# A change to a kernel

A Trainium2 kernel in Tile. Each change is traced through the code before it is run; then its result is given, and at the end why.

## The inputs

From the reference program:

~~~python
D_MODEL = 2048
BATCH = 1
SEQ = 512
DEPTH = 1
CHUNK = 64
PLE_DIM = 256
EPS = 1e-6
ATT_HEAD_DIM = 64
ATT_WIDTH = D_MODEL // 2
ATT_HEADS = ATT_WIDTH // ATT_HEAD_DIM
BAND_CHUNKS = 9
MAX_REL_DIST = 256
GLA_HEADS = 4
GLA_WIDTH = D_MODEL // 2
GLA_DV = GLA_WIDTH // GLA_HEADS
GLA_KEY_WIDTH = GLA_WIDTH // 2
GLA_DK = GLA_KEY_WIDTH // GLA_HEADS
GLA_GATE_RANK = 16
GLA_GATE_TAU = 16.0
MIX_WIDTH = ATT_WIDTH + GLA_WIDTH
IN_SPLITS = (ATT_WIDTH, ATT_WIDTH, ATT_WIDTH,
             GLA_KEY_WIDTH, GLA_KEY_WIDTH,
             GLA_WIDTH, GLA_WIDTH,
             GLA_GATE_RANK)
IN_PROJ_WIDTH = sum(IN_SPLITS)
D_FF = 5632
CONV_WIDTH = 3
kernel_name = "hybrid_chunked_attn_gla_convffn_ple"
_drawn_inputs = setup_inputs
def setup_inputs(seed: int = 0) -> dict:
    key = jax.random.key(seed)
    ks = jax.random.split(key, 20)
    f32 = jnp.float32
    def nrm(k, shape, scale):
        return jax.random.normal(k, shape, f32) * scale
    def gain(k, shape):
        return 1.0 + 0.05 * jax.random.normal(k, shape, f32)
    return {
        "x": nrm(ks[0], (BATCH, SEQ, D_MODEL), 1.0),
        "p": nrm(ks[1], (DEPTH, BATCH, SEQ, PLE_DIM), 1.0),
        "norm_mix_w": gain(ks[2], (DEPTH, D_MODEL)),
        "w_in": nrm(ks[3], (DEPTH, D_MODEL, IN_PROJ_WIDTH), D_MODEL ** -0.5),
        "att_rel_bias": nrm(ks[4], (DEPTH, ATT_HEADS, 2 * MAX_REL_DIST + 1), 0.3),
        "w_gla_gate_up": nrm(ks[5], (DEPTH, GLA_GATE_RANK, GLA_KEY_WIDTH), GLA_GATE_RANK ** -0.5),
        "b_gla_gate": nrm(ks[6], (DEPTH, GLA_KEY_WIDTH), 0.5),
        "gla_norm_w": gain(ks[7], (DEPTH, GLA_DV)),
        "w_out": nrm(ks[8], (DEPTH, MIX_WIDTH, D_MODEL), MIX_WIDTH ** -0.5),
        "norm_ffn_w": gain(ks[9], (DEPTH, D_MODEL)),
        "w_ffn_up": nrm(ks[10], (DEPTH, D_MODEL, 2 * D_FF), D_MODEL ** -0.5),
        "w_ffn_conv": nrm(ks[11], (DEPTH, CONV_WIDTH, 2 * D_FF), CONV_WIDTH ** -0.5),
        "b_ffn_conv": nrm(ks[12], (DEPTH, 2 * D_FF), 0.02),
        "w_ffn_down": nrm(ks[13], (DEPTH, D_FF, D_MODEL), D_FF ** -0.5),
        "norm_ple_w": gain(ks[14], (DEPTH, D_MODEL)),
        "w_ple_gate": nrm(ks[15], (DEPTH, D_MODEL, D_MODEL), D_MODEL ** -0.5),
        "w_ple_proj": nrm(ks[16], (DEPTH, PLE_DIM, D_MODEL), PLE_DIM ** -0.5),
        "final_norm_w": gain(ks[17], (D_MODEL,)),
    }
def setup_inputs(seed=0):
    import zlib
    import numpy as np
    out = dict(_drawn_inputs(seed))
    spreads = {}
    factors = {'gla_norm_w': 2.707, 'b_ffn_conv': 4.21, 'norm_ple_w': 21.289, 'att_rel_bias': 3.219}
    for name, (base, spread) in spreads.items():
        noise = np.random.default_rng([zlib.crc32(name.encode()), seed]).standard_normal(out[name].shape)
        drawn = base * np.exp(spread * noise) if base else spread * noise
        out[name] = __import__('jax').numpy.asarray(drawn.astype(out[name].dtype))
    for name, factor in factors.items():
        out[name] = (out[name] * factor).astype(out[name].dtype)
    return out
~~~

## The kernel

This version passes the check below. Parts that the changes do not touch are left out, as marked.

~~~python
from contextlib import ExitStack
import concourse.bass as bass
import concourse.tile as tile
from concourse import mybir
from concourse.masks import make_identity
from concourse._compat import with_exitstack
F32 = mybir.dt.float32
F32R = mybir.dt.float32r
I32 = mybir.dt.int32
AF = mybir.ActivationFunctionType
ALU = mybir.AluOpType
P = 128
T = 512
D = 2048
KD = D // P
CHUNK = 64
NCH = T // CHUNK
TT = T // P
EPS = 1e-6
DFF = 5632
FB = DFF // P
CHUNKS = (16, 14, 14)
TAU = 16.0
NEG = -1.0e30
OPS = ("R11", "R21", "R22", "N1", "T3", "N2", "T4")
PRODUCTS = {"P1": ("L11", "R11", "A"), "P2": ("L12", "R21", "B"), "P6": ("S2", "N2", "A"), "P5": ("S1", "N1", "C"),
# ... lines 27 to 36 stand in the diff
    PSUM = bass.MemoryType.PSUM
    cp = ctx.enter_context(tc.tile_pool(name="const", bufs=1))
    tp = ctx.enter_context(tc.tile_pool(name="tmp", bufs=2))
    pg = ctx.enter_context(tc.tile_pool(name="pages", bufs=1))
    dp = ctx.enter_context(tc.tile_pool(name="dram", bufs=1, space=bass.MemoryType.DRAM))
    hctx = ExitStack()
    hp = hctx.enter_context(tc.tile_pool(name="h", bufs=1))
    pctx = ExitStack()
    pm = pctx.enter_context(tc.tile_pool(name="pm", bufs=4, space=PSUM))
    pa = pctx.enter_context(tc.tile_pool(name="pa", bufs=4, space=PSUM))
    class InOrder:
        def __init__(self, engine):
            self.engine, self.on = engine, False
# ... lines 50 to 57 left out
    vec, act, ten = InOrder(nc.vector), InOrder(nc.scalar), InOrder(nc.tensor)
    ident = cp.tile([P, P], F32, name="ident")
    make_identity(nc, ident)
    ones = cp.tile([P, P], F32, name="ones")
    nc.gpsimd.memset(ones, 1.0)
    epst = cp.tile([P, 1], F32, name="epst")
    nc.gpsimd.memset(epst, EPS)
    warm = cp.tile([P, 1], F32, name="warm")
    nc.scalar.activation(warm, ones[:, 0:1], AF.Copy)
    pw = pa.tile([P, T], F32, tag="aux", name="pw")
    for _ in range(11):
        nc.tensor.matmul(pw[:, :P], ones, ones, start=True, stop=True)
    acc = cp.tile([P, T], F32, name="acc")
    rb = cp.tile([P, T], F32, name="rb")
# ... lines 72 to 74 left out
    def page(ring, name, dt=F32, shape=(P, 1024)):
# ... lines 76 to 79 left out
        return page_pool(tag).tile(list(shape), dt, tag=tag, name=name)
    late = []
    def page_pool(tag):
        return late[0] if tag in LATE else pg
# ... lines 84 to 86 left out
    def psum_aux(name):
        return aux[0](name)
    def wtile(src, name, parts=1, between=None):
# ... lines 90 to 105 left out
    def proj(po, srcs, acts, name, order=None):
        nk = len(acts)
        order = list(order or range(nk))
        per = 8
        tiles = {}
        for i, kt in enumerate(order):
            h = kt // per
            if h not in tiles:
                tiles[h] = srcs[h] if isinstance(srcs[h], tuple) else wtile(srcs[h], f"{name}_{h}")
# ... lines 115 to 117 left out
    def split(dst, src):
        nc.scalar.activation(dst[:, 0, :], src, AF.Copy)
        nc.vector.tensor_tensor(dst[:, 1, :], src, dst[:, 0, :].bitcast(F32), ALU.subtract)
    def split_scaled(dst, src, col):
        nc.scalar.activation(dst[:, 0, :], src, AF.Copy, scale=col)
        nc.vector.scalar_tensor_tensor(dst[:, 1, :], src, col, dst[:, 0, :].bitcast(F32), ALU.mult, ALU.subtract)
    def sq_acc(src, first, cl=slice(0, T)):
        if first:
            act.activation(acc[:, cl], src, AF.Square)
        else:
            s = tp.tile([P, T], F32, tag="sq", name="sq")[:, cl]
            act.activation(s, src, AF.Square)
            vec.tensor_tensor(acc[:, cl], acc[:, cl], s, ALU.add)
    def rstd_tok(parts, n, dst):
        nt = parts[0].shape[1] // P
        ms = psum_aux("ms")
        for t in range(nt):
            for i, sumsq in enumerate(parts):
                ten.matmul(ms[:, t:t + 1], sumsq[:, t * P:(t + 1) * P], ones[:, 0:1],
                                 start=i == 0, stop=i == len(parts) - 1)
        w = tp.tile([P, 3 * TT], F32, tag="tok", name="tok")
        a, y, t = w[:, 0:nt], w[:, TT:TT + nt], w[:, 2 * TT:2 * TT + nt]
        vec.tensor_scalar(a, ms[:, 0:nt], 1.0 / n, EPS, ALU.mult, ALU.add)
        act.activation(y, a, AF.Sqrt)
        vec.reciprocal(y, y)
        vec.tensor_tensor(t, y, y, ALU.mult)
        vec.scalar_tensor_tensor(t, t, -0.5, a, ALU.mult, ALU.mult)
        vec.scalar_tensor_tensor(dst, t, 1.5, y, ALU.add, ALU.mult)
    def rstd_bc(rt):
        nt = rt.shape[1]
        dg = tp.tile([P, T], F32, tag="dg", name="dg", bufs=1)
        for t in range(nt):
            vec.tensor_scalar(dg[:, t * P:(t + 1) * P], ident, rt[:, t:t + 1], None, ALU.mult)
        pb = psum_aux("pb")[:, :nt * P]
        ten.matmul(pb, ones, dg[:, :nt * P], start=True, stop=True)
        return pb
    def rstd_wide(sumsq, n, dst):
        c = sumsq.shape[1]
        ms = psum_aux("msw")[:, :c]
        ten.matmul(ms, ones, sumsq, start=True, stop=True)
        act.activation(dst, ms, AF.Ln, scale=1.0 / n, bias=epst)
        a = tp.tile([P, T], F32, tag="nwa", name="nwa", bufs=1)[:, :c]
        t = tp.tile([P, T], F32, tag="dg", name="nwt", bufs=1)[:, :c]
        vec.tensor_scalar(a, ms, 1.0 / n, EPS, ALU.mult, ALU.add)
        act.activation(dst, dst, AF.Exp, scale=-0.5)
        vec.tensor_tensor(t, dst, dst, ALU.mult)
        vec.scalar_tensor_tensor(t, t, -0.5, a, ALU.mult, ALU.mult)
        vec.scalar_tensor_tensor(dst, t, 1.5, dst, ALU.add, ALU.mult)
    def slot(i, name, dt=F32R):
        return hp.tile([P, 2, T], dt, tag=f"h{i}", name=name)
    pairs = [pg.tile([P, 2, T], F32, tag=t, name=f"pair_{t}") for t in PAIR_TAGS]
# ... lines 169 to 174 left out
    h1 = []
    def load_input(kt):
        if kt == 0:
            nc.sync.dma_start(cols, A["cols"])
        xt = xslot(kt, f"x0_{kt}")
        nc.sync.dma_start(xt, A["x"][kt])
        h = slot(kt, f"h1_{kt}")
        split_scaled(h, xt, nmix[:, kt:kt + 1])
        h1.append(h)
        return xt
    def vproj(src, V, start=False):
        for c in range(2):
            ps = [psum_mm(f"v{c}_{t}") for t in range(TT)]
            for kp in range(KD // 2):
                first = start and c == 0
                xs = []
# ... lines 191 to 200 left out
                for j in range(2):
                    kt = 2 * kp + j
                    wh = hi[:, j * T:(j + 1) * T]
                    wl = lo[:, j * T:(j + 1) * T]
# ... lines 205 to 218 left out
        r = tp.tile([P, T], F32, tag="sq", name="r")
# ... lines 220 to 222 left out
    with ExitStack() as mix:
        vp = mix.enter_context(tc.tile_pool(name="v", bufs=1, side="right"))
        with ExitStack() as gctx:
# ... lines 226 to 256 left out
            def gt(name, tag, bufs=1, cols=T):
                return gp.tile([P, cols], F32, tag=tag, name=name, bufs=bufs)
            def gla_proj(hd):
# ... lines 260 to 272 left out
                last = cs3[:, :, CHUNK - 1:CHUNK]
# ... lines 274 to 304 left out
            def gla_core(hd, eb, en, dd, dec2):
# ... lines 306 to 324 left out
                at = attn_t[hd % 2]
# ... lines 326 to 329 left out
                for t in range(TT - 1):
                    pu = psum_aux("pu")[:, 0:256]
                    nc.tensor.matmul(pu, kT[:, t * P:(t + 1) * P], V[:, t, hd * 256:(hd + 1) * 256], start=True, stop=True)
                    S[t + 1] = gt(f"S{t + 1}", f"S{t + 1}", 1, 256)
                    if t == 0:
                        nc.vector.tensor_copy(S[1], pu)
                    else:
                        d = 2 * NCH + t
                        nc.vector.scalar_tensor_tensor(S[t + 1], S[t], dec2[:, d:d + 1], pu, ALU.mult, ALU.add)
                o = []
                s2 = gt("s2", "s2")
                for vb in range(2):
                    po = psum_aux("po")
                    for t in range(TT):
                        sl = slice(t * P, (t + 1) * P)
                        c0 = hd * 256 + vb * P
                        nc.tensor.matmul(po[:, sl], V[:, t, c0:c0 + P], at[:, sl], start=True, stop=t == 0)
                        if t > 0:
                            nc.tensor.matmul(po[:, sl], S[t][:, vb * P:(vb + 1) * P], eb2[:, sl], start=False, stop=True)
                    ov = xslot(8 + 2 * hd + vb, f"o{hd}_{vb}")
                    nc.vector.tensor_copy(ov, po)
                    if vb == 0:
                        nc.scalar.activation(s2, ov, AF.Square)
                    else:
                        s3 = tp.tile([P, T], F32, tag="sq", name="s3")
                        nc.scalar.activation(s3, ov, AF.Square)
                        nc.vector.tensor_tensor(s2, s2, s3, ALU.add)
                    o.append(ov)
                rg = gt("rg", "rg")
                rstd_wide(s2, 256, rg)
                for vb in range(2):
                    nc.vector.scalar_tensor_tensor(o[vb], o[vb], gnw[:, vb:vb + 1], rg, ALU.mult, ALU.mult)
                    onorm.append(o[vb])
            st = gla_proj(0)
            for hd in range(1, 4):
                nxt = gla_proj(hd)
                gla_core(hd - 1, *st)
                st = nxt
            gate_block(0)
            gate_block(1)
            gla_core(3, *st)
        Va = vp.tile([P, TT, 1024], F32, tag="V", name="Va")
        ya = []
        with ExitStack() as actx:
            ap = actx.enter_context(tc.tile_pool(name="att", bufs=1, side="right"))
            def att_q(b):
                pq = psum_mm("pqa")
                proj(pq, [A["w_blk"][b, i] for i in range(2)], h1, f"wqa{b}")
                qf = ap.tile([P, T], F32, tag="qkf", name="qf")
                nc.vector.scalar_tensor_tensor(qf, pq, 0.125, rb, ALU.mult, ALU.mult)
                Q = [ap.tile([P, T], F32R, tag=f"Q{s}", name=f"Q{s}") for s in range(2)]
                for s in range(2):
                    a, z = s * 64, 64 - s * 64
                    nc.scalar.activation(Q[s][a:a + 64], qf[a:a + 64], AF.Copy)
                    nc.vector.tensor_tensor(Q[s][z:z + 64], qf[a:a + 64], Q[s][a:a + 64].bitcast(F32), ALU.subtract)
# ... lines 385 to 436 left out
            def att_out(b, PT):
                py = psum_aux("py")
                for kt in range(TT):
                    for s in range(2):
                        c0 = (2 * b + s) * 64
# ... lines 442 to 463 left out
    late.append(ctx.enter_context(tc.tile_pool(name="late", bufs=1, side="right", reuse_waits="tile")))
    shim = late[0].tile([P, 240], F32, tag="shim", name="shim")
    nc.gpsimd.memset(shim, 0.0)
    xa = ctx.enter_context(tc.tile_pool(name="xa", bufs=1, side="right", reuse_waits="tile"))
    def scratch(name, shape):
        return dp.tile(list(shape), F32, name=name)
# ... lines 470 to 475 left out
    def store_pair(xd, k, a, b, parts=None):
        t = page("x", "tp").rearrange("p (o t) -> p o t", o=4)
        a0, a1, b0, b1 = a[:, 0:256], a[:, 256:512], b[:, 0:256], b[:, 256:512]
# ... lines 479 to 496 left out
    ps_ = xtile("N2", 1, "ps").rearrange("p h (k t) -> p k h t", k=2)
# ... lines 498 to 508 left out
    xb.append(ctx.enter_context(tc.tile_pool(name="xb", bufs=1, reuse_waits="tile")))
    pad = xb[0].tile([P, 8], F32, tag="pad", name="pad")
    nc.gpsimd.memset(pad, 0.0)
    nc.sync.dma_start(cw, A["conv"])
    ppd = scratch("ppd", (8, 2, P, T))
    for m4 in range(4):
        hi, lo = wtile(A["w_ple_proj"][m4], f"wpp{m4}")
        for i in range(0, 4, 2):
            o = xtile(("R22", "T4")[i // 2], 0, "pp", F32)[:, 0, :].rearrange("p (s t) -> p s t", s=2)
            for s in range(2):
                m = 4 * m4 + i + s
                pp = psum_mm("pp")
                for k in range(2):
                    c0 = ((i + s) * 2 + k) * P
                    mm3(pp, hi[:, c0:c0 + P], lo[:, c0:c0 + P], ps_[:, k], k == 0, k == 1)
                nc.scalar.activation(o[:, s, :], pp, AF.Copy)
                nc.sync.dma_start(ppd[m % 8, m // 8], o[:, s, :])
    pctx.close()
    pp_ = ctx.enter_context(tc.tile_pool(name="banks", bufs=1, space=PSUM, reuse_waits="tile"))
    nbank = [0]
    def aux_bank(name):
        nbank[0] += 1
# ... lines 531 to 547 stand in the diff
            self.x[op, g] = t
            nc.sync.dma_start(t[:, 1, :w].bitcast(F32), self.xd[op, g][:, :w])
        def split(self, op, g):
            w = self.n[g] * 256
            t = self.x[op, g]
            raw = t[:, 1, :w]
# ... lines 554 to 594 stand in the diff
            if name[0] == "L":
                nc.sync.dma_start(t, src(name))
            else:
                nc.sync.dma_start(t, src("L21"))
                nc.gpsimd.dma_start(t, src("L22" if name == "S1" else "L11"), accum_op=ALU.add)
    def used(unit, name):
        unit.uses[name] -= 1
        if unit.uses[name] == 0:
            free.append(unit.tag[name])
            issue()
    def make(unit, name):
        if name not in unit.made:
            return
        unit.made.discard(name)
# ... lines 609 to 616 stand in the diff
                unit.made.discard("S3")
                nc.gpsimd.dma_start(w("L21"), w("L11"), accum_op=ALU.add)
# ... lines 619 to 626 stand in the diff
            make(unit, "S1")
            if "S3" in unit.made or unit.sums == "dve":
                vec.tensor_tensor(w("L21"), w("L21"), w("L11"), ALU.add)
                used(unit, "L11")
        else:
            vec.tensor_tensor(w("S2"), w("S2"), w("L12"), ALU.add)
            used(unit, "L12")
    def prep(i):
        if i >= len(steps):
            return
        unit, prod = steps[i]
# ... lines 638 to 650 stand in the diff
        act.activation(hi[:, :n], raw[:, :n], AF.Copy)
# ... lines 652 to 670 stand in the diff
            kw = {} if fresh else {"skip_group_check": True}
            ten.matmul(t, hi[:, w], x[:, 0, c], start=fresh and k == 0, stop=False, **kw)
# ... lines 673 to 679 stand in the diff
                         "P7": ("C22", -1), "P3": ("C12", 1), "P4": ("C21", -1)}[prod]
        s, h = int(quarter[1]) - 1, int(quarter[2]) - 1
        dst = unit.o[:, s, 256 * h:256 * h + 256]
        if quarter not in unit.have:
            unit.have.add(quarter)
            act.activation(dst, t, AF.Copy, scale=float(sign))
# ... lines 686 to 692 stand in the diff
    h2d, h3d = operand_scratch("h2", 8), operand_scratch("h3", 8)
    gd = [operand_scratch(f"g{i}", n // 2) for i, n in enumerate(CHUNKS)]
    x3d = scratch("x3d", (8, P, 2, T))
    def load_x(src, unit):
        unit.xs = page("c", "xs").rearrange("p (s t) -> p s t", s=2)
        nc.sync.dma_start(unit.xs, src[unit.u])
    def squares(t, first):
        for s in range(2):
            sq_acc(t[:, s, :], first and s == 0)
    def residual(dst, unit):
        vec.tensor_tensor(unit.xs, unit.o, unit.xs, ALU.add)
        nc.sync.dma_start(dst[unit.u], unit.xs)
    def normed(xd, col, unit):
        m = unit.u
        for s in range(2):
            act.activation(unit.o[:, s, :], unit.xs[:, s, :], AF.Copy, scale=col[:, m + 8 * s:m + 8 * s + 1])
        store_pair(xd, m, unit.o[:, 0, :], unit.o[:, 1, :])
    def last_quarter(nxt, col):
        def quarter(unit, name):
            m, s, h = unit.u, int(name[1]) - 1, int(name[2]) - 1
            c = slice(256 * h, 256 * h + 256)
            vec.tensor_tensor(unit.xs[:, s, c], unit.o[:, s, c], unit.xs[:, s, c], ALU.add)
            act.activation(unit.o[:, s, c], unit.xs[:, s, c], AF.Copy, scale=col[:, m + 8 * s:m + 8 * s + 1])
# ... lines 716 to 723 stand in the diff
                vec.tensor_tensor(t["T3"], b1, a1, ALU.subtract)
            if name == "C21":
                vec.scalar_tensor_tensor(t["T4"], t["N2"], -1.0, b0, ALU.mult, ALU.subtract)
        return quarter
    def after_norm(dst, xd, col):
# ... lines 729 to 741 stand in the diff
        f = unit.u
        def scale():
            vec.tensor_tensor(unit.o, unit.o, rb2, ALU.mult)
            unit.c = page("c", "cv").rearrange("p (s t) -> p s t", s=2)
        def tap(s, j):
# ... lines 747 to 750 left out
            else:
                d = 2 - j
                vec.scalar_tensor_tensor(c[:, d:], u[:, :T - d], cw[:, blk, j:j + 1], c[:, d:], ALU.mult, ALU.add)
# ... lines 754 to 756 left out
        def join():
            ci, k, second = unit.slot
            if second:
                store_pair(gd[ci], k, held[0], unit.c[:, 1, :])
# ... lines 761 to 765 left out
    def load_gate(unit):
        load_x(streams[3], unit)
        unit.pp = page("x", "ppl").rearrange("p (s t) -> p s t", s=2)
        nc.sync.dma_start(unit.pp, ppd[unit.u].rearrange("s p t -> p s t"))
    def gate_steps(unit, c=slice(0, T)):
        o, w, xs = unit.o[:, :, c], c.stop - c.start, unit.xs[:, :, c]
        sq = lambda h: sq_acc(xs[:, h, :], unit.first and h == 0, c)
        return [(0, lambda: vec.tensor_tensor(o, o, rb[:, None, c].broadcast_to([P, 2, w]), ALU.mult)),
                (0, lambda: act.activation(o, o, AF.Sigmoid)),
# ... lines 775 to 781 stand in the diff
                    begin=lambda u: load_x(streams[0], u))]
    order, f0, slots = [], 0, {}
    for ci, n in enumerate(CHUNKS):
        for k in range(n // 2):
            for second in range(2):
                f = f0 + k + second * n // 2
                order.append(f)
# ... lines 789 to 795 stand in the diff
    mids = streams[1:3] + [scratch("x2d_", (8, P, 2, T)), streams[3]]
# ... lines 797 to 824 stand in the diff
    def reload(i):
        t = xtile(("R11", "R21")[i // 2], i % 2, "x3", F32)
        for j in range(2):
            m = 2 * i + j
            if m < 6:
                x3[m] = t[:, j, :].rearrange("p (s t) -> p s t", s=2)
                nc.sync.dma_start(x3[m], x3d[m])
# ... lines 832 to 843 stand in the diff
            stages[0].split(op, g)
    prep(0)
    prep(1)
# ... lines 847 to 882 stand in the diff
            ten.matmul(ms[:, t:t + 1], acc[:, c.start + t * P:c.start + t * P + P], ones[:, 0:1], start=True, stop=True)
        return ms
    def rstd_begin(ms):
        w = tp.tile([P, 3 * TT], F32, tag="tok", name="tok")
        vec.tensor_scalar(w[:, 0:2], ms[:, 0:2], 1.0 / D, EPS, ALU.mult, ALU.add)
        act.activation(w[:, 2:4], w[:, 0:2], AF.Sqrt)
        return w
    def rstd_end(w):
        a, y, t, r = (w[:, 2 * q:2 * q + 2] for q in range(4))
        vec.reciprocal(y, y)
        vec.tensor_tensor(t, y, y, ALU.mult)
        vec.scalar_tensor_tensor(t, t, -0.5, a, ALU.mult, ALU.mult)
        vec.scalar_tensor_tensor(r, t, 1.5, y, ALU.add, ALU.mult)
        return r
    def spread(r, c):
# ... lines 898 to 905 stand in the diff
        for m in ms:
            t = x3[m][:, :, c]
            if m < 6:
                vec.tensor_tensor(t, t, pb[:, None, :].broadcast_to([P, 2, 256]), ALU.mult)
            else:
                for s in range(2):
# ... lines 912 to 946 stand in the diff
    k, m = w.shape
    return np.ascontiguousarray(w.reshape(k // 1024, 8, P, m // P, P).transpose(3, 0, 2, 1, 4).reshape(m // P, k // 1024, P, 1024))
def _vblocks(w):
    import numpy as np
    return np.ascontiguousarray(w.reshape(KD // 2, 2, P, 2, T).transpose(3, 0, 2, 1, 4).reshape(2, KD // 2, P, 1024))
def _layout(x, p, norm_mix_w, w_in, att_rel_bias, w_gla_gate_up, b_gla_gate, gla_norm_w,
            w_out, norm_ffn_w, w_ffn_up, w_ffn_conv, b_ffn_conv, w_ffn_down,
            norm_ple_w, w_ple_gate, w_ple_proj, final_norm_w):
# ... lines 955 to 958 left out
    a = {
# ... lines 960 to 971 left out
        "w_ple_gate": _blocks(w_ple_gate[0]),
# ... lines 973 to 975 left out
    for ci, n in enumerate(CHUNKS):
        wd = w_ffn_down[0][f0 * P:(f0 + n) * P]
        a[f"w_dn{ci}"] = c(wd.reshape(2, n // 2, P, KD, P).transpose(3, 0, 2, 1, 4).reshape(KD, 2, P, n // 2 * P))
        f0 += n
    pos = np.arange(P)[:, None] + (T - P) - np.arange(T)[None, :]
    a["bias"] = c(att_rel_bias[0][:, np.clip(pos, -256, 256) + 256])
    return a
def kernel(**inputs):
    import numpy as np
# ... lines 985 to 991 stand in the diff
    out = nc.dram_tensor("out_0", (KD, P, T), F32, kind="ExternalOutput").ap()
    with tile.TileContext(nc) as tc:
        encoder_block(tc, A, out)
    r = run_bass_kernel_spmd(nc, [{"in_" + n: a for n, a in arrays.items()}], core_ids=[0])
    y = r.results[0]["out_0"]
    return np.ascontiguousarray(y.reshape(D, T).T).reshape(1, T, D)
~~~

## The check

Each version is built for the chip and then run in the instruction-level simulator with its race detector on. The run must end, and the outputs must be finite and agree with the reference within bounds. A version can fail by a data race, a semaphore race, a deadlock, NaN or inf, wrong values, a read of memory that it has not written, or a refusal by the build. The simulator fills memory that was never written with NaN and refuses most reads of bytes that still belong to an earlier tile. Tile gives a tile its slot at its first write; tiles of one tag take their slots in the order in which the code first writes them, while other ready work may be reordered; a deadlock over slots is found when the kernel is built.

## Change 1, to the kernel above

~~~diff
--- before.py
+++ after.py
@@ -27,10 +27,10 @@
             "P7": ("S3", "T3", "A"), "P3": ("S4", "R22", "C"), "P4": ("L22", "T4", "A")}
 PLAIN = ("P1", "P2", "P6", "P5", "P7", "P3", "P4")
 HALVES = ("P1", "P2", "P6", "P7", "P4", "P5", "P3")
-RINGS = {"wr": ("r0", "r1", "r2"), "wh": ("h0", "h1", "h2"), "wl": ("l0", "l1", "l2"), "u": ("u0", "u1"),
-         "c": ("c0", "c1"), "x": ("x0", "x1")}
+RINGS = {"wr": ("r0", "r1", "r2"), "wh": ("h0", "h1", "h2"), "wl": ("l0", "l1", "l2"), "u": ("u0", "u1", "u2"),
+         "c": ("c0", "c1", "c2"), "x": ("x0", "x1")}
 PAIR_TAGS = ("r3", "r4", "r5", "r6", "r7", "u0", "u1", "c0")
-LATE = ("c1", "x0", "x1")
+LATE = ("c1", "x0", "x1", "u2", "c2", "r8")
 @with_exitstack
 def encoder_block(ctx: ExitStack, tc: tile.TileContext, A, out):
     nc = tc.nc
@@ -531,17 +531,21 @@
         return pp_.tile([P, T], F32, tag=f"b{6 + nbank[0] % 2}", name=name)
     aux[0] = aux_bank
     class Stage:
-        def __init__(self, name, units, kb, xd, weights, after, sums, edge, last=PLAIN, begin=None, chained=False):
+        def __init__(self, name, units, kb, xd, weights, after, sums, edge, last=PLAIN, begin=None, begin_at=0,
+                     chained=False, spread=(0, 0)):
             self.name, self.kb, self.xd, self.weights, self.after = name, kb, xd, weights, after
-            self.begin = begin
-            self.chained, self.tail, self.quarter = chained, None, None
-            self.n = (4, kb - 4 - chained)
+            self.begin, self.begin_at, self.spread = begin, begin_at, spread
+            self.chained, self.tail, self.quarter = chained, [None, None], None
+            self.n = (4, kb - 4 - 2 * chained)
             self.x = {}
             n = len(units)
-            self.units = [Unit(self, u, last if i == n - 1 else PLAIN, edge if i in (0, n - 1) else sums)
+            self.units = [Unit(self, u, last if i >= n - 2 else PLAIN, edge if i < 2 or i >= n - 2 else sums)
                           for i, u in enumerate(units)]
-            self.units[-1].last = True
             self.units[0].first = True
+            for i in range(2):
+                self.units[i].head = i
+                self.units[n - 2 + i].last = i
+            self.groups = [self.units[:2]] + [[u] for u in self.units[2:-2]] + [self.units[-2:]]
         def load(self, op, g):
             w = self.n[g] * 256
             t = xtile(op, g, f"{self.name}_{op}{g}")
@@ -554,41 +558,49 @@
             act.activation(t[:, 0, :w], raw.bitcast(F32), AF.Copy)
             vec.tensor_tensor(raw, raw.bitcast(F32), t[:, 0, :w].bitcast(F32), ALU.subtract)
             if self.chained and g == 1:
-                c, src = slice(768, 1024), self.tail[op]
-                act.activation(t[:, 0, c], src, AF.Copy)
-                vec.tensor_tensor(t[:, 1, c], src, t[:, 0, c].bitcast(F32), ALU.subtract)
-    LOADS = {"dma": ("L11", "L12", "S1", "S3", "L22"), "dve": ("L11", "L12", "L21", "L22"),
-             "s3": ("L11", "L12", "L21", "L22")}
+                for i in range(2):
+                    c, src = slice(512 + 256 * i, 768 + 256 * i), self.tail[i][op]
+                    act.activation(t[:, 0, c], src, AF.Copy)
+                    vec.tensor_tensor(t[:, 1, c], src, t[:, 0, c].bitcast(F32), ALU.subtract)
+    NEEDS = {"dma": ("L11", "L12", "S1", "S2*", "S3", "L22"), "dve": ("L11", "L12", "L21", "L22", "S1*", "S2*"),
+             "s3": ("L11", "L12", "L21", "L22", "S1*", "S2*")}
     class Unit:
         def __init__(self, stage, u, order, sums):
             self.stage, self.u, self.order, self.sums = stage, u, order, sums
-            self.first = self.last = False
+            self.first, self.head, self.last = False, None, None
             self.w, self.tag = {}, {}
             if sums == "dma":
                 self.uses = dict(L11=2, L12=2, S1=2, S2=2, S3=1, L22=1)
                 self.made = {"S2", "S4"}
-                self.owed = 1
             else:
                 self.uses = dict(L11=3, L12=2, S1=2, S2=2, L21=2, L22=2)
                 self.made = {"S1", "S2", "S3", "S4"}
-                self.owed = 2
             self.parts = dict(C11=2, C12=2, C22=2, C21=1)
             self.have = set()
+            self.left = dict(A=4, B=1, C=2)
             self.o = None
             self.banks = {}
-    free = [f"r{i}" for i in range(8)]
+    free = [f"r{i}" for i in range(9)]
     wanted = []
     def raw_page(unit, name):
         unit.tag[name] = free.pop(0)
-        t = pg.tile([P, 1024], F32, tag=unit.tag[name], name=name.lower())
+        t = page_pool(unit.tag[name]).tile([P, 1024], F32, tag=unit.tag[name], name=name.lower())
         unit.w[name] = t
         return t
+    def made_page(unit, name):
+        wanted.remove((unit, name + "*"))
+        return raw_page(unit, name)
     def issue():
-        while wanted:
-            unit, name = wanted[0]
-            if len(free) <= sum(u.owed for u in units[max(0, unit.index - 2):unit.index]):
+        kept, i = 0, 0
+        while i < len(wanted):
+            unit, name = wanted[i]
+            if len(free) <= kept:
                 return
-            wanted.pop(0)
+            if name[-1] == "*":
+                kept += 1
+                i += 1
+                continue
+            wanted.pop(i)
             n = unit.stage.kb * P
             t = raw_page(unit, name)[:, :n]
             src = lambda q: unit.stage.weights(unit.u, q)
@@ -609,8 +621,7 @@
         n = unit.stage.kb * P
         w = lambda q: unit.w[q][:, :n]
         if name == "S1":
-            unit.owed -= 1
-            vec.tensor_tensor(raw_page(unit, "S1")[:, :n], w("L21"), w("L22"), ALU.add)
+            vec.tensor_tensor(made_page(unit, "S1")[:, :n], w("L21"), w("L22"), ALU.add)
             used(unit, "L21")
             used(unit, "L22")
             if unit.sums == "s3":
@@ -619,8 +630,7 @@
                 used(unit, "L11")
         elif name == "S2":
             make(unit, "S1")
-            unit.owed -= 1
-            vec.tensor_tensor(raw_page(unit, "S2")[:, :n], w("S1"), w("L11"), ALU.add)
+            vec.tensor_tensor(made_page(unit, "S2")[:, :n], w("S1"), w("L11"), ALU.add)
             used(unit, "S1")
             used(unit, "L11")
         elif name == "S3":
@@ -638,13 +648,15 @@
         name = PRODUCTS[prod][0]
         n = unit.stage.kb * P
         make(unit, name)
-        if prod == unit.order[0]:
+        if prod == unit.order[0] and unit.sums != "dma":
             make(unit, "S1")
         if i + 1 < len(steps):
             nxt, p = steps[i + 1]
-            if nxt is unit and not (PRODUCTS[p][0] == "S4" and "P6" not in unit.w and prod != "P6"):
-                if not (prod == "P6" and PRODUCTS[p][0] == "S4"):
-                    make(unit, PRODUCTS[p][0])
+            q = PRODUCTS[p][0]
+            if (nxt is unit or nxt.paired) and (q != "S4" or "P6" in nxt.w):
+                make(nxt, q)
+        if i > 0 and steps[i - 1][1] == "P6" and steps[i - 1][0].paired:
+            make(steps[i - 1][0], "S4")
         key = {"S4": "S2"}.get(name, "L21" if name == "S3" and unit.sums != "dma" else name)
         raw = unit.w[key]
         hi, lo = page("wh", "wh", F32R), page("wl", "wl", F32R)
@@ -652,19 +664,20 @@
         vec.tensor_tensor(lo[:, :n], raw[:, :n], hi[:, :n].bitcast(F32), ALU.subtract)
         unit.w[prod] = hi, lo
         used(unit, key)
-    def product(unit, prod, at=None, between=None):
+    banks = [f"b{i}" for i in range(6)]
+    def bank(name):
+        tag = banks.pop(0)
+        return tag, pp_.tile([P, T], F32, tag=tag, name=name)
+    def product(unit, prod):
         _, op, b = PRODUCTS[prod]
         fresh = b not in unit.banks
         if fresh:
-            tag = "ABC".index(b) + 3 * (unit.index % 2)
-            unit.banks[b] = pp_.tile([P, T], F32, tag=f"b{tag}", name="acc" + b)
-        t = unit.banks[b][:, 0:256]
+            unit.banks[b] = bank("acc" + b)
+        t = unit.banks[b][1][:, 0:256]
         hi, lo = unit.w[prod]
         st = unit.stage
         kb = st.kb
         for k in range(kb):
-            if k == at:
-                between()
             x = st.x[op, k // 4]
             c = slice(k % 4 * 256, k % 4 * 256 + 256)
             w = slice(k * P, k * P + P)
@@ -673,7 +686,12 @@
             ten.matmul(t, hi[:, w], x[:, 1, c], start=False, stop=False, **kw)
             ten.matmul(t, lo[:, w], x[:, 0, c], start=False, stop=k == kb - 1, **kw)
     def collect(unit, prod):
-        t = unit.banks[PRODUCTS[prod][2]][:, 0:256]
+        b = PRODUCTS[prod][2]
+        tag, t = unit.banks[b]
+        t = t[:, 0:256]
+        unit.left[b] -= 1
+        if unit.left[b] == 0:
+            banks.append(tag)
         if unit.o is None:
             unit.o = page("u", "u").rearrange("p (s t) -> p s t", s=2)
         quarter, sign = {"P1": ("C11", 1), "P2": ("C11", 1), "P6": ("C12", 1), "P5": ("C22", -1),
@@ -686,7 +704,7 @@
         else:
             vec.tensor_tensor(dst, dst, t, ALU.add if sign > 0 else ALU.subtract)
         unit.parts[quarter] -= 1
-        if unit.last and unit.stage.quarter and unit.parts[quarter] == 0:
+        if unit.last is not None and unit.stage.quarter and unit.parts[quarter] == 0:
             unit.stage.quarter(unit, quarter)
     x_in = A["x"].rearrange("(s m) p t -> m p s t", s=2)
     streams = [x_in] + [scratch(f"x{i}d", (8, P, 2, T)) for i in range(1, 4)]
@@ -716,8 +734,8 @@
             a0, a1, b0, b1 = (unit.o[:, i // 2, 256 * (i % 2):256 * (i % 2) + 256] for i in range(4))
             if name == "C11":
                 t = page("x", "tp").rearrange("p (o t) -> p o t", o=4)
-                nxt().tail = dict(R11=a0, R21=b0, R22=b1, N1=t[:, 0, :], T3=t[:, 1, :], N2=t[:, 2, :], T4=t[:, 3, :])
-            t = nxt().tail
+                nxt().tail[unit.last] = dict(R11=a0, R21=b0, R22=b1, N1=t[:, 0, :], T3=t[:, 1, :], N2=t[:, 2, :], T4=t[:, 3, :])
+            t = nxt().tail[unit.last]
             if name == "C12":
                 vec.tensor_tensor(t["N1"], a0, a1, ALU.subtract)
                 vec.scalar_tensor_tensor(t["N2"], t["N1"], -1.0, b1, ALU.mult, ALU.subtract)
@@ -729,13 +747,14 @@
         def after(unit):
             first = unit.first
             sq = lambda h: sq_acc(unit.xs[:, h, :], first and h == 0)
-            if unit.last:
-                return [(0, lambda: nc.sync.dma_start(dst[unit.u], unit.xs)), (2, lambda: sq(0)), (4, lambda: sq(1))]
+            if unit.last is not None:
+                at = 6 + unit.last
+                return [(0, lambda: nc.sync.dma_start(dst[unit.u], unit.xs)), (at, lambda: sq(0)), (at + 1, lambda: sq(1))]
             return [(0, lambda: residual(dst, unit)), (1, lambda: normed(xd, col, unit)), (3, lambda: sq(0)),
                     (4, lambda: sq(1))]
         return after
     def after_add(dst):
-        return lambda unit: [(2 if unit.first else 0, lambda: residual(dst, unit))]
+        return lambda unit: [(2 if unit.head == 0 else 0, lambda: residual(dst, unit))]
     rb2 = rb[:, None, :].broadcast_to([P, 2, T])
     held = {}
     def after_up(unit):
@@ -775,7 +794,7 @@
                 (1, lambda: vec.tensor_tensor(o, o, unit.pp[:, :, c], ALU.mult)),
                 (2, lambda: vec.tensor_tensor(xs, xs, o, ALU.add)), (3, lambda: sq(0)), (4, lambda: sq(1))]
     def after_gate(unit):
-        keep = [] if unit is units[-2] else [(3, lambda: nc.sync.dma_start(x3d[unit.u], unit.xs))]
+        keep = [] if unit.last is not None else [(3, lambda: nc.sync.dma_start(x3d[unit.u], unit.xs))]
         return gate_steps(unit) + keep
     blk2 = lambda w: lambda m, q: w[m + 8 * (q[1] == "2"), int(q[2]) - 1]
     stages = [Stage("wo", list(range(8)), 8, mixd, blk2(A["w_out"]), after_norm(streams[1], h2d, nffn), "s3", "dma",
@@ -789,7 +808,7 @@
                 slots[f] = (ci, k, second)
         f0 += n
     stages.append(Stage("up", order, 8, h2d, lambda f, q: A["w_up"][f + FB * (q[1] == "2"), int(q[2]) - 1], after_up,
-                        "dma", "dma", chained=True))
+                        "dma", "dma", chained=True, spread=(2, 5)))
     stages[0].quarter = last_quarter(lambda: stages[1], nffn)
     for u in stages[1].units:
         u.slot = slots[u.u]
@@ -797,28 +816,41 @@
     for ci, n in enumerate(CHUNKS):
         stages.append(Stage(f"dn{ci}", list(range(8)), n // 2, gd[ci], blk2(A[f"w_dn{ci}"]),
                             after_add(mids[ci + 1]) if ci < 2 else after_norm(streams[3], h3d, nple),
-                            "dve", "dma", begin=lambda u, s=mids[ci]: load_x(s, u)))
-    stages.append(Stage("pg", list(range(8)), 8, h3d, blk2(A["w_ple_gate"]), after_gate, "s3", "s3", last=HALVES,
-                        begin=load_gate, chained=True))
+                            "dve", "dma", begin=lambda u, s=mids[ci]: load_x(s, u), begin_at=0 if ci else 8))
+    stages.append(Stage("pg", list(range(8)), 8, h3d, blk2(A["w_ple_gate"]), after_gate, "s3", "dma", last=HALVES,
+                        begin=load_gate, begin_at=11, chained=True, spread=(2, 5)))
     stages[4].quarter = last_quarter(lambda: stages[5], nple)
     units = [u for st in stages for u in st.units]
     steps = []
-    for i, u in enumerate(units):
-        u.index = i
-        steps += [(u, p) for p in u.order]
-    for u in units:
-        wanted += [(u, name) for name in LOADS[u.sums]]
+    base = {}
+    for st in stages:
+        for group in st.groups:
+            base[group[0]] = base[group[-1]] = len(steps)
+            steps += [(u, p) for p in group[0].order for u in group]
+            for u in group:
+                u.paired = len(group) > 1
+            need = [[(u, name) for name in NEEDS[u.sums]] for u in group]
+            wanted += [e for es in zip(*need) for e in es]
     issue()
-    agenda = [[] for _ in range(len(steps) + 14)]
+    agenda = [[] for _ in range(len(steps) + 20)]
     for a, b in zip(stages, stages[1:]):
-        i0 = 7 * a.units[-1].index
-        for n, p in enumerate(b.units[0].order):
+        i0 = base[a.units[-1]]
+        for n, p in enumerate(PLAIN):
             op = PRODUCTS[p][1]
-            done = [PRODUCTS[q][1] for q in a.units[-1].order].index(op)
             for g in range(2):
-                start = max(done + 1, 3) if g and b.chained else done + 1
+                start = 2 * n + 2 + g
+                if g and b.chained:
+                    start = max(start, 5)
+                at = 2 * n + (10 if g else 7)
+                if g and b.chained and op in ("R21", "T4"):
+                    at = max(at, 14)
                 agenda[i0 + start].append((0, lambda b=b, op=op, g=g: b.load(op, g)))
-                agenda[i0 + (6 + n if g else max(done + 4, n + 3))].append((1, lambda b=b, op=op, g=g: b.split(op, g)))
+                agenda[i0 + at].append((1, lambda b=b, op=op, g=g: b.split(op, g)))
+    for st in stages:
+        for group in st.groups:
+            for n, u in enumerate(group):
+                if st.begin:
+                    agenda[base[u] + n + (st.begin_at if u.head is not None else 0)].append((0, lambda u=u: u.stage.begin(u)))
     x3 = {}
     out2 = out.rearrange("(s m) p t -> m p s t", s=2)
     lo_half, hi_half = slice(0, 256), slice(256, T)
@@ -832,12 +864,15 @@
     def weigh(m):
         for s in range(2):
             act.activation(x3[m][:, s, :], x3[m][:, s, :], AF.Copy, scale=nfin[:, m + 8 * s:m + 8 * s + 1])
-    end = len(steps) - 7
+    def half(unit, c):
+        for n, (_, f) in enumerate(gate_steps(unit, c)):
+            f()
+    end = len(steps) - 14
     for n in range(2):
-        agenda[end + 1].append((0, lambda n=n: reload(n)))
-        agenda[end + 2].append((0, lambda n=n: reload(2 + n)))
+        agenda[end + 2].append((0, lambda n=n: reload(n)))
+    agenda[end + 7].append((0, lambda: reload(2)))
     for m in range(4):
-        agenda[end + 3 + m // 2].append(((1, 3, 1, 1)[m], lambda m=m: weigh(m)))
+        agenda[end + 5 + m].append((2, lambda m=m: weigh(m)))
     for op in [PRODUCTS[p][1] for p in PLAIN]:
         for g in range(2):
             stages[0].load(op, g)
@@ -847,36 +882,28 @@
     for e in (vec, act, ten):
         e.on = True
     for i, (unit, prod) in enumerate(steps):
-        j = i % 7
         st = unit.stage
-        if j == (6 if st.name == "dn0" and unit.first else 0) and st.begin:
-            st.begin(unit)
         todo = sorted(agenda[i], key=lambda x: x[0])
         for k, f in todo:
             if k == 0:
                 f()
         prep(i + 2)
-        if i == len(steps) - 1:
+        if i == len(steps) - 4:
             break
         product(unit, prod)
         for k, f in todo:
             if 0 < k < 3:
                 f()
-        if j == 6 and unit.first and st.chained:
+        if st.chained and i == base[st.units[0]] + 11:
             rstd_wide(acc, D, rb)
         collect(unit, prod)
-        for k, f in todo:
-            if k == 3:
-                f()
-        if unit is units[-1]:
+        if st is stages[-1] and unit.last is not None:
             if prod == "P4":
-                for n, (_, f) in enumerate(gate_steps(unit, lo_half)):
-                    f()
-                    if n == 1:
-                        weigh(4)
-        elif j == 6:
+                half(unit, lo_half)
+        elif prod == unit.order[-1]:
+            wait = st.spread[unit.head] if unit.head is not None else 0
             for at, f in st.after(unit):
-                agenda[i + 1 + at].append((2, f))
+                agenda[i + 1 + at + wait].append((2, f))
     def mean_square(c):
         ms = psum_aux("ms")
         for t in range(2):
@@ -898,8 +925,7 @@
         dg = tp.tile([P, T], F32, tag="dg", name="dg", bufs=1)[:, c]
         for t in range(2):
             vec.tensor_scalar(dg[:, t * P:(t + 1) * P], ident, r[:, t:t + 1], None, ALU.mult)
-        tag = 3 * ((unit.index + 1) % 2) + c.start // 256
-        pb = pp_.tile([P, T], F32, tag=f"b{tag}", name="pb")[:, :256]
+        pb = bank("pb")[1][:, :256]
         ten.matmul(pb, ones, dg, start=True, stop=True)
         return pb
     def finish(c, pb, ms):
@@ -912,35 +938,57 @@
                     vec.scalar_tensor_tensor(t[:, s, :], t[:, s, :], nfin[:, m + 8 * s:m + 8 * s + 1], pb,
                                              ALU.mult, ALU.mult)
             (nc.sync if m % 2 else nc.scalar).dma_start(out2[m][:, :, c], t)
-    got = []
-    product(unit, prod, 5, lambda: got.append(mean_square(lo_half)))
-    w0 = rstd_begin(got[0])
-    collect(unit, prod)
-    x3[6], x3[7] = units[-2].xs, unit.xs
+    u6, u7 = units[-2:]
+    x3[6], x3[7] = u6.xs, u7.xs
+    def begin_half(unit, c):
+        o = unit.o[:, :, c]
+        vec.tensor_tensor(o, o, rb[:, None, c].broadcast_to([P, 2, 256]), ALU.mult)
+        act.activation(o, o, AF.Sigmoid)
+    def end_half(unit, c):
+        o, xs = unit.o[:, :, c], unit.xs[:, :, c]
+        vec.tensor_tensor(o, o, unit.pp[:, :, c], ALU.mult)
+        vec.tensor_tensor(xs, xs, o, ALU.add)
+        sqs = []
+        for s in range(2):
+            q = tp.tile([P, T], F32, tag="sq", name="sq")[:, c]
+            act.activation(q, xs[:, s, :], AF.Square)
+            sqs.append(q)
+        return sqs
+    def sum_half(sqs, c):
+        for q in sqs:
+            vec.tensor_tensor(acc[:, c], acc[:, c], q, ALU.add)
     c = hi_half
-    o, xs = unit.o[:, :, c], unit.xs[:, :, c]
-    vec.tensor_tensor(o, o, rb[:, None, c].broadcast_to([P, 2, 256]), ALU.mult)
-    act.activation(o, o, AF.Sigmoid)
+    product(u6, "P5")
+    prep(len(steps) - 1)
+    collect(u6, "P5")
+    weigh(4)
+    product(u7, "P5")
+    collect(u7, "P5")
+    ms0 = mean_square(lo_half)
+    w0 = rstd_begin(ms0)
     weigh(5)
+    product(u6, "P3")
     r0 = rstd_end(w0)
+    collect(u6, "P3")
+    begin_half(u6, c)
     pb0 = spread(r0, lo_half)
-    vec.tensor_tensor(o, o, unit.pp[:, :, c], ALU.mult)
-    vec.tensor_tensor(xs, xs, o, ALU.add)
-    sqs = []
-    for s in range(2):
-        q = tp.tile([P, T], F32, tag="sq", name="sq")[:, c]
-        act.activation(q, xs[:, s, :], AF.Square)
-        sqs.append(q)
+    product(u7, "P3")
+    q6 = end_half(u6, c)
     finish(lo_half, pb0, range(1))
-    for q in sqs:
-        vec.tensor_tensor(acc[:, c], acc[:, c], q, ALU.add)
+    sum_half(q6, c)
+    collect(u7, "P3")
+    begin_half(u7, c)
+    finish(lo_half, pb0, range(1, 2))
+    q7 = end_half(u7, c)
+    finish(lo_half, pb0, range(2, 3))
+    sum_half(q7, c)
     ms1 = mean_square(hi_half)
-    finish(lo_half, pb0, range(1, 2))
+    finish(lo_half, pb0, range(3, 4))
     w1 = rstd_begin(ms1)
-    finish(lo_half, pb0, range(2, 3))
+    finish(lo_half, pb0, range(4, 5))
     r1 = rstd_end(w1)
     pb1 = spread(r1, hi_half)
-    finish(lo_half, pb0, range(3, 8))
+    finish(lo_half, pb0, range(5, 8))
     finish(hi_half, pb1, range(8))
 def _blocks(w):
     import numpy as np
@@ -985,7 +1033,7 @@
     import concourse.bacc as bacc
     from concourse.bass_utils import run_bass_kernel_spmd
     arrays = _layout(**{k: np.asarray(v) for k, v in inputs.items()})
-    nc = bacc.Bacc("TRN2", target_bir_lowering=False, num_devices=1)
+    nc = bacc.Bacc("TRN2", target_bir_lowering=False, num_devices=1, dynamic_dma_scratch_size=4096)
     A = {}
     for n, a in arrays.items():
         A[n] = nc.dram_tensor("in_" + n, a.shape, mybir.dt.from_np(a.dtype), kind="ExternalInput").ap()
~~~

### Trace

1. Hunks in order.
- `RINGS`/`LATE`: `u` and `c` go from 2 to 3 tags; `u2`, `c2`, `r8` sit in the late pool.
- `Stage`: first two and last two units become pairs; adds `tail[2]`, `head`, `last`, `groups`; a chained stage has `n = (4, kb-6)`.
- `split`: two 256-column tails, at 512 and 768.
- `NEEDS`, `Unit.left`, `free` of 9, `made_page`, `issue` with starred reservations.
- `make`/`prep`: which sums are made early.
- `bank`/`product`/`collect`: queue of `b0`..`b5`.
- `last_quarter`, `after_norm`, `after_add`, `after_gate`: per-unit tails, later squares.
- Stage list: `spread=(2, 5)`, `begin_at`, gate edge `dma`.
- Steps, `base`, agenda: interleaved pairs, new split times.
- Final tail: the last four products by hand.
- Builder: `dynamic_dma_scratch_size=4096`.

2. Space. Three late pages of 1024 fp32 add 3 × 4096 = 12288 bytes per partition. The Trainium skill gives 16 KiB for the descriptor scratch; 16384 - 4096 = 12288 comes back. The growth equals the gain.

3. Raw pages, `wo` pair u0, u1 (`dma`). Nine free: L11, L12, S1 for both take 6. Two starred S2 reserve 2, S3 of u0 takes one, and 2 remain. prep(3) makes u0's S2 and frees L11, so u1's S3 loads (1 left). prep(4) makes u1's S2, frees L11, and u0's L22 loads. prep(5) and prep(6) make S4 and free L12. By prep(13) u2 has its four loads and two reserved pages.
Middle `s3` unit: S1 at its P1, S2 at its P2, both from reserved pages. At u5's end, six loads plus S3 for the next pair are in and 2 are free, the same state as at the start. For `dve`, L11 is freed at P5's prep instead, and the counts meet again by P4. No empty pop and no missing `w` key.

4. Is S4 written into S2 before P6 has read S2? prep(4) builds u0's `hi, lo` from S2, and prep(5) makes u0's S4 afterwards. For u1 it is prep(5), then prep(6). `"P6" in nxt.w` guards the single units. Closed.

5. Banks. A serves P1, P6, P7, P4 (`A=4`), B serves P2 (`B=1`), C serves P5, P3 (`C=2`). A pair holds A, A and one B at a time, then C, C after B has been returned, at most four of six. Each is appended after its last collect. In the tail both A and B banks are back before `spread` pops. Closed.

6. Final tail. `end = len(steps) - 14`; the loop stops at end+10, before P5 of u6. `weigh` runs at end+5 to end+8, so none is dropped. `x3d[5]` is stored at end+3 and `reload(2)` is at end+7. `prep(len(steps) - 1)` follows `product(u6, "P5")`, so the three-page `wh` ring holds. Under `HALVES`, C11 and C21 are done at P4, as `half(unit, lo_half)` needs. Closed.

7. `x` ring. `load_gate` of the gate stage's u2 is at base+14, while u0's `pp` is last read at 15+1 = 16. The load is on `nc.sync`, not wrapped by `InOrder`, and u0's multiply does not need u2's page. It simply waits. The `tp` tails are read until `T4` at 22, which is next base+8, before `begin_at=11`. Closed.

8. `c` ring, `wo` to `up`. The last two `xs` are squared through step 22, next base+8. `up` takes `unit.c` for u0 at base+15. Closed there.

9. `u` ring, `wo` to `up`. Let i0 be the base of the last `wo` pair. `collect` takes `unit.o = page("u", "u")` for wo.u6 at i0+0 and wo.u7 at i0+1. The next pair takes up.u0.o at i0+14 and up.u1.o at i0+15. Ring size is 3. Are four of these alive at once?
The tails say `R22=b1`, where b1 is `unit.o[:, 1, 256:512]`, for both wo.u6 and wo.u7. R22 belongs to P3, index 5 in `PLAIN`, so its g=1 split is at `2 * 5 + 10` = 20, i.e. up's base+6, kind 1. `src = self.tail[i][op]` reads both pages there, through `act.activation(t[:, 0, c], src, AF.Copy)` and a `vec` subtract.
up.u0.o is written at base+0 and next read or added to by P2's collect at base+2, then stays in use past its own scaling at base+15, since the taps read it. So wo.u6.o, wo.u7.o and up.u0.o fill all three slots at base+1, whichever slot the ring picks.

10. The first write of up.u1.o is `act.activation(dst, t, AF.Copy, ...)` in `collect` at base+1. It needs a slot. The two `wo` slots are released only after R22's split at base+6; the up.u0.o slot comes later still. The split is also issued by `act`.
Could the split run first? Its data does not depend on up.u1.o, and free reordering would allow it. But `act` is `InOrder(nc.scalar)`, and `e.on = True` is set before the loop. The body of `InOrder` is left out; its name and switch indicate program order on each engine. Then the collect waits for the slot, the slot for the split, and the split for the collect: a cycle.

11. Did the earlier schedule have this? With two pages and unpaired units, up.u0.o at base+0 took wo.u6.o's slot, which no split read, and up.u1.o came at base+7. R22's split was at i0+6+5 = i0+11, base+4, already emitted. The old order had no such backward wait; pairing moves the second page from base+7 to base+1 and R22's split from base+4 to base+6. One more page does not cover two tail pages plus two new ones.

12. The same shape returns at dn2 to `pg`: dn2.u6.o and dn2.u7.o are held by `R22` until pg base+6, and pg.u1.o is wanted at base+1. At `up` to dn0, up's second-last `o` is scaled at 13 and tapped afterwards, while dn0.u1.o is wanted at 15; the tap times are left out, so that one stays open.

13. Weighing. Pages, banks, operand order, space and the final tail close. The ring of `u` pages needs four live tiles in three slots at the first chained boundary, and the release stands later on the same ordered engine. That would be found as a slot deadlock while the kernel is built, ahead of any value. What remains open is whether `InOrder` is a hard order; if it is soft, the split can move ahead and nothing else found fails. The forecast is a deadlock.

Verdict before the run: it deadlocks (chance of passing: 27 in 100).

### Result

The version deadlocked.

~~~text
DeadlockException: Deadlock detected!
Tile l22_7523 (needed by I-7524, InstDMACopy from kernel.py::608) is waiting for a slot of tag 'r7' of pool 'pages' (bufs=1); all of that tag's slots are held by l12_7073.
Tile l11_7558 (needed by I-7559, InstDMACopy from kernel.py::608) is waiting for a slot of tag 'r0' of pool 'pages' (bufs=1); all of that tag's slots are held by l12_7106.
Tile l12_7564 (needed by I-7565, InstDMACopy from kernel.py::608) is waiting for a slot of tag 'r1' of pool 'pages' (bufs=1); all of that tag's slots are held by s1_7140.
Tile s1_7601 (needed by I-7602, InstDMACopy from kernel.py::610) is waiting for a slot of tag 'r8' of pool 'late' (bufs=1); all of that tag's slots are held by s1_7177.
Tile s3_7677 (needed by I-7678, InstDMACopy from kernel.py::610) is waiting for a slot of tag 'r6' of pool 'pages' (bufs=1); all of that tag's slots are held by s3_7290.
Tile l22_7713 (needed by I-7714, InstDMACopy from kernel.py::608) is waiting for a slot of tag 'r5' of pool 'pages' (bufs=1); all of that tag's slots are held by s3_7446.
Tile l11_7753 (needed by I-7754, InstDMACopy from kernel.py::608) is waiting for a slot of tag 'r4' of pool 'pages' (bufs=1); all of that tag's slots are held by s2_7444.
Tile u_7480 (needed by I-7481, InstActivation from kernel.py::53) is waiting for a slot of tag 'u0' of pool 'pages' (bufs=1); all of that tag's slots are held by u_6894.
Tile l12_7784 (needed by I-7785, InstDMACopy from kernel.py::608) is waiting for a slot of tag 'r2' of pool 'pages' (bufs=1); all of that tag's slots are held by s2_7482.
Tile s1_7815 (needed by I-7816, InstDMACopy from kernel.py::610) is waiting for a slot of tag 'r3' of pool 'pages' (bufs=1); all of that tag's slots are held by l22_7484.
If the tiles on a line above must be live at the same time, raise bufs= for their tag or give some of them another tag.
  line 1041, in kernel: with tile.TileContext(nc) as tc:
~~~

## Trying a fix

Steps 9 and 10 found this: u_7480 is up.u1.o, at base+1; u_6894 is wo.u6.o on tag u0, held for R22's split at base+6. The r lines queue behind. Step 12's dn2 to pg is alike; up to dn0 stays open, on the left-out tap times of the second-last o.

~~~diff
--- before.py
+++ after.py
@@ -845,4 +845,6 @@
                 if g and b.chained and op in ("R21", "T4"):
                     at = max(at, 14)
+                if g and b.chained and op == "R22":
+                    at = 15
                 agenda[i0 + start].append((0, lambda b=b, op=op, g=g: b.load(op, g)))
                 agenda[i0 + at].append((1, lambda b=b, op=op, g=g: b.split(op, g)))
@@ -903,5 +905,7 @@
         elif prod == unit.order[-1]:
             wait = st.spread[unit.head] if unit.head is not None else 0
-            for at, f in st.after(unit):
+            for at, f in sorted(st.after(unit), key=lambda x: x[0]):
+                if st is stages[1] and unit.last == 0:
+                    at = min(at, 2)
                 agenda[i + 1 + at + wait].append((2, f))
     def mean_square(c):
~~~

R22's second split now runs at i0+15, after its load at 13 and C22's last collect at 9, and ahead of the collect that needs wo.u6.o's slot. The cap puts the second-last up unit's work at 13 to 15 in its old order, before dn0.u1.o is written. No page or byte is added. The risks are the left-out taps, and a ring or raw-page fault at a later boundary that this deadlock hid. Passing is more likely than not. Chance of passing: 66 in 100.

The patched version passed the check.

The run confirms that the build now orders every instruction and the outputs agree; the patched version was not run on a chip. R22's earlier split cures the fault and keeps the pairing and the three-page ring. It gives up five steps of slack for that split. The cap of 2 on the second-last `up` unit rests on left-out tap times, packs its later work closer, and was not tested alone, so its need is not proven.

## Why change 1 failed

The deciding rule, from the check's account of Tile and the message: with one slot to a tag (bufs=1), a first write waits until its tag's holder is released, and a release that stands behind that write on an ordered engine never comes. Before the change the unpaired units kept each such release ahead of the write, as step 11 sets out.

On a chip. The build stops while the instructions are being ordered, so no program exists and nothing reaches a chip.

The trace in hindsight. Steps 9 and 10 decided it, and their counts hold. Step 10 rested on the left-out body of `InOrder`; the stuck activation was issued there, and the deadlock fits a hard order. Step 12 left the `up` to dn0 tap times open. The pass does not settle whether the cap was needed, because the patched version has it. Its other instance, dn2 to `pg`, has the same shape, and the same moved split covers it. The patched version passed the whole check, values included.

To carry over. When a change moves the first write of a ring's page earlier or a read of an older page later, count the pages of that ring live at that first write. If the write needs a slot that is still held, check that nothing its release depends on stands behind the write on an ordered engine.
